# A change to a kernel

A Trainium2 kernel in Tile. Each change is traced through the code before it is run; then its result is given, and at the end why.

## The inputs

From the reference program:

~~~python
D_MODEL = 1024
BATCH = 1
SEQ = 1024
DEPTH = 2
DEC_BATCH = 8
DEC_SEQ = 1
PAST_LEN = 2048
PAGE_SIZE = 128
HEAD_DIM = 64
DILATED_GROUPS = ((128, 1), (512, 4), (2048, 16))
N_DIL = len(DILATED_GROUPS)
HEADS_PER_GROUP = 4
ATT_QKV = N_DIL * HEADS_PER_GROUP * HEAD_DIM
ATT_OUT = HEADS_PER_GROUP * HEAD_DIM
CONV_DIM = D_MODEL - ATT_OUT
CONV_WIDTH = 31
D_IN = 3 * ATT_QKV + 2 * CONV_DIM
D_FF = 4 * D_MODEL
ROT_DIM = HEAD_DIM // 4
ROPE_THETA = 500000.0
BLK = 128
ATT_SCALE = HEAD_DIM ** -0.5
RMS_EPS = 1e-6
LN_EPS = 1e-5
NEG_INF = -1e30
kernel_name = "hybrid_dilated_attn_conformer_decoder_step"
_drawn_inputs = setup_inputs
def setup_inputs(seed: int = 0) -> dict:
    key = jax.random.key(seed)
    ks = jax.random.split(key, 20)
    f32 = jnp.float32
    def nrm(k, shape, scale):
        return jax.random.normal(k, shape, f32) * scale
    def kv_shape(w):
        return (DEPTH, DEC_BATCH, 2, min(w, PAST_LEN), HEADS_PER_GROUP, HEAD_DIM)
    return {
        "x_prompt": nrm(ks[0], (BATCH, SEQ, D_MODEL), 1.0),
        "x_sample": nrm(ks[1], (DEC_BATCH, DEC_SEQ, D_MODEL), 1.0),
        "cache_kv_w128": nrm(ks[2], kv_shape(DILATED_GROUPS[0][0]), 1.0),
        "cache_kv_w512": nrm(ks[3], kv_shape(DILATED_GROUPS[1][0]), 1.0),
        "cache_kv_w2048": nrm(ks[4], kv_shape(DILATED_GROUPS[2][0]), 1.0),
        "state_conv": nrm(ks[5], (DEPTH, DEC_BATCH, CONV_WIDTH - 1, CONV_DIM), 0.5),
        "w_in": nrm(ks[6], (DEPTH, D_MODEL, D_IN), D_MODEL ** -0.5),
        "w_o": nrm(ks[7], (DEPTH, D_MODEL, D_MODEL), D_MODEL ** -0.5),
        "conv_w": nrm(ks[8], (DEPTH, CONV_WIDTH, CONV_DIM), CONV_WIDTH ** -0.5),
        "conv_b": nrm(ks[9], (DEPTH, CONV_DIM), 0.02),
        "conv_ln_g": 1.0 + nrm(ks[10], (DEPTH, CONV_DIM), 0.02),
        "conv_ln_b": nrm(ks[11], (DEPTH, CONV_DIM), 0.02),
        "norm_mix": 1.0 + nrm(ks[12], (DEPTH, D_MODEL), 0.02),
        "norm_ffn": 1.0 + nrm(ks[13], (DEPTH, D_MODEL), 0.02),
        "w_up": nrm(ks[14], (DEPTH, D_MODEL, D_FF), D_MODEL ** -0.5),
        "w_down": nrm(ks[15], (DEPTH, D_FF, D_MODEL), D_FF ** -0.5),
        "norm_final": 1.0 + nrm(ks[16], (D_MODEL,), 0.02),
    }
def setup_inputs(seed=0):
    import zlib
    import numpy as np
    out = dict(_drawn_inputs(seed))
    spreads = {}
    factors = {'conv_ln_g': 3.756, 'conv_ln_b': 4.519, 'norm_final': 8.102, 'norm_ffn': 4.282}
    for name, (base, spread) in spreads.items():
        noise = np.random.default_rng([zlib.crc32(name.encode()), seed]).standard_normal(out[name].shape)
        drawn = base * np.exp(spread * noise) if base else spread * noise
        out[name] = jnp.asarray(drawn.astype(out[name].dtype))
    for name, factor in factors.items():
        out[name] = (out[name] * factor).astype(out[name].dtype)
    return out
~~~

## The kernel

This version passes the check below. Parts that the changes do not touch are left out, as marked.

~~~python
from contextlib import ExitStack, contextmanager, nullcontext
import concourse.bass as bass
import concourse.tile as tile
from concourse import mybir
from concourse._compat import with_exitstack
F32 = mybir.dt.float32
F32R = mybir.dt.float32r
AF = mybir.ActivationFunctionType
ALU = mybir.AluOpType
AX = mybir.AxisListType
PSUM = bass.MemoryType.PSUM
DRAM = bass.MemoryType.DRAM
P = 128
D = 1024
KD = D // P
SEQ = 1024
NB = 8
TOK = SEQ + NB
# ... lines 19 to 21 left out
CD = 768
NCT = CD // P
# ... lines 24 to 27 left out
BANKS = {'mm': 2, 'sc': 2, 'tr': 2, 'pv': 1, 'ln': 1}
# ... lines 29 to 38 left out
TH = TOK // 2
TQ = TH // 2
# ... lines 41 to 48 left out
SCORES_LATER = 600
# ... lines 50 to 79 left out
):
    nc = tc.nc
    const = ctx.enter_context(tc.tile_pool(name="const", bufs=1))
    wp = ctx.enter_context(tc.tile_pool(name="wp", bufs=1))
    xs = ctx.enter_context(tc.tile_pool(name="xs", bufs=1))
    tp = ctx.enter_context(tc.tile_pool(name="tp", bufs=1))
    dp = ctx.enter_context(tc.tile_pool(name="dp", bufs=1, space=DRAM))
    state = {"piece": 0, "next": 0, "bank": 0, "norm": 1, "lent": []}
    def open_banks(name):
        state["scope"] = ExitStack()
        state["ps"] = state["scope"].enter_context(tc.tile_pool(name=name, bufs=1, space=PSUM, reuse_waits="tile"))
# ... lines 91 to 96 left out
    def bank(tag, name):
        return state["ps"].tile([P, 512], F32, tag=tag, name=name, bufs=BANKS[tag])
# ... lines 99 to 108 left out
    def ps_s(name):
        return state["ps"].tile([P, 2, 256], F32, tag="sc", name=name, bufs=2)
    def ps_t(name):
        return state["ps"].tile([P, 4, P], F32, tag="tr", name=name, bufs=2)
    def ps_o(name):
        return state["ps"].tile([P, 4, P], F32, tag="pv", name=name, bufs=1)
# ... lines 115 to 133 left out
    def later(off):
        tc.cur_priority += off
        yield
        tc.cur_priority -= off
    def next_piece():
        with later(-min(PIECE_SOON, tc.cur_priority)):
            return piece()
    def load_piece(i, pool, tag, bufs):
        n = state["piece"]
        state["piece"] = n + 1
        raw = pool.tile([P, 2, 256], F32, tag=tag, name=f"raw{i}", bufs=bufs)
        ld = state["load"] = nc.sync.dma_start(raw, wst[i])
        if copies:
            with tc.issue_after(ld.ins):
# ... lines 148 to 150 left out
    def split_piece(raw, name):
# ... lines 152 to 154 left out
        state["lo"] = nc.vector.tensor_tensor(lo, raw, hi.bitcast(F32), op=ALU.subtract)
        return hi, lo
    def piece():
        i = state["next"]
        state["next"] = i + 1
# ... lines 160 to 171 left out
    for l in range(DEPTH):
        for b in range(NB):
            for kv in range(2):
                for g, (win, _) in enumerate(GROUPS):
                    n = (win - 1) * 256
                    src = caches[g][l, b, kv].rearrange("t h d -> (t h d)")
                    dst = kvs[g][l, b, kv].rearrange("t h d -> (t h d)")
# ... lines 179 to 181 left out
                    for q in range(parts):
                        o = q * rows * step
                        s_ap = src[256 + o:256 + o + rows * step].rearrange("(r c) -> r c", r=rows)
                        d_ap = dst[o:o + rows * step].rearrange("(r c) -> r c", r=rows)
                        copies.append(lambda s_ap=s_ap, d_ap=d_ap: nc.sync.dma_start(d_ap, s_ap))
    class InOrder:
        def __init__(self):
            self.last = None
        def __call__(self, emit):
            with tc.issue_after(self.last.ins) if self.last else nullcontext():
# ... lines 192 to 195 left out
    def big(name, dt=F32):
        return tp.tile([P, TOK], dt, tag="big", name=name, bufs=3)
    def act(k, name):
        return tp.tile([P, TOK], F32, tag="act", name=name, bufs=NCT) if k < NCT else big(name)
    def spare(name):
        return tp.tile([P, TOK], F32, tag="out", name=name, bufs=2)
    def norm_split(xk, gcol, nm, by_chunks=False):
        xh, xl, acc = [], [], None
        for k in range(KD):
            x = xk(k)
            h = xs.tile([P, TOK], F32R, tag="xh", name=f"xh{nm}_{k}", bufs=8)
            lo = xs.tile([P, TOK], F32R, tag="xl", name=f"xl{nm}_{k}", bufs=8)
            for a, b in ((0, CHUNKS[1][0]), (CHUNKS[1][0], TOK)) if k == 0 and by_chunks else ((0, TOK),):
                nc.scalar.activation(h[:, a:b], x[:, a:b], AF.Copy, scale=gcol(k))
                nc.vector.scalar_tensor_tensor(lo[:, a:b], x[:, a:b], gcol(k), h[:, a:b].bitcast(F32), op0=ALU.mult, op1=ALU.subtract)
            xh.append(h)
            xl.append(lo)
            if acc is None:
                acc = tp.tile([P, TOK], F32, tag="acc", name=f"acc{nm}", bufs=1)
            with later(NORM_LATER):
                if k == 0:
                    nc.scalar.activation(acc, x, AF.Square)
                else:
                    sq = spare(f"sq{nm}_{k}")
# ... lines 220 to 223 left out
    def newton(y, v, t):
        nc.vector.scalar_tensor_tensor(t, y, -0.5, y, op0=ALU.mult, op1=ALU.mult)
        nc.vector.tensor_tensor(t, t, v, op=ALU.mult)
        nc.vector.scalar_tensor_tensor(y, t, 1.5, y, op0=ALU.add, op1=ALU.mult)
    def rstd_from(acc, n, eps, nm, tmp, rounds, bank_of=ps_x, more=()):
# ... lines 229 to 231 left out
        for chunks in rounds:
            p = bank_of(f"rs{nm}{chunks[0][0]}")
            at, m = [], 0
            for lo, w in chunks:
# ... lines 236 to 240 left out
                at.append(m)
# ... lines 242 to 244 left out
            nc.vector.tensor_scalar(v, p[:, :m], 1.0 / n, eps, op0=ALU.mult, op1=ALU.add)
# ... lines 246 to 253 left out
    def quarter_sums(p, sq, first=True, last=True):
        m = TH // 4
        for q in range(4):
            state["sum"] = nc.tensor.matmul(p[32 * q:32 * q + 32, 0:m], ones[:, 0:32], sq[:, m * q:m * q + m], start=first, stop=last,
                                            tile_position=(0, 32 * q), skip_group_check=True)
    def rstd_sums(acc, a, nm, p, more=()):
# ... lines 260 to 263 left out
    def power(p, nm):
        m = TH // 4
        r = big(f"rh{nm}")
        v, y, t = (r[:, 130 * j:130 * j + m] for j in range(3))
        nc.vector.tensor_scalar(v, p[:, :m], 1.0 / D, 1e-6, op0=ALU.mult, op1=ALU.add)
# ... lines 269 to 271 left out
    def rstd_spread(y, acc, a, bank_of):
        m = TH // 4
        for c in range(2):
            b = bank_of(f"rbh{a}{c}")
            for q in range(2):
                state["sum"] = nc.tensor.matmul(b[:, m * q:m * q + m], spread[:, 2 * c + q, :], y, start=True, stop=True)
            nc.scalar.activation(acc[:, a + TQ * c:a + TQ * c + TQ], b[:, :TQ], AF.Copy)
# ... lines 279 to 284 left out
    def layer(l, x_dram, xin, last):
        nm = f"L{l}"
        xh, xl, rstd, norm_rest = xin
        with ExitStack() as pa:
# ... lines 289 to 291 left out
            def columns():
                rd = dp.tile([TOK], F32, tag="rd", name=f"rd{nm}", bufs=1)
# ... lines 294 to 306 left out
            with tc.issue_after(state["load"].ins):
# ... lines 308 to 310 left out
            c_t = [None] * NCT
# ... lines 312 to 317 left out
            snew = ap_.tile([NB, 4, 3], F32, tag="snew", name=f"snew{nm}")
            def utmp(name):
                return ap_.tile([P, CW - 1 + SEQ], F32, tag="u", name=name, bufs=2)[:, 0:TOK]
            def fir(l, j, u, c):
                hw = SEQ // 2
                bx = ap_.tile([P, 2, hw + 16], F32, tag="bx", name=f"bx{nm}_{j}", bufs=1)
                b, xs_ = bx[:, 0], bx[:, 1]
                nc.vector.tensor_tensor(xs_[:, 0:hw + 15], u[:, 0:SEQ + 30:2], u[:, 1:SEQ + 30:2], op=ALU.add)
                nc.gpsimd.memset(b[:, 0:1], 0.0)
# ... lines 327 to 339 stand in the diff
                return bx
            def glu(j, pieces):
                gt = big(f"gt{nm}_{j}")
                u = ap_.tile([P, CW - 1 + SEQ], F32, tag="u", name=f"u{nm}_{j}", bufs=2)
                us = ap_.tile([P, NB, CW], F32, tag="us", name=f"us{nm}_{j}", bufs=1)
                nc.sync.dma_start(us[:, :, 0:CW - 1], stateT[l, j])
                nc.gpsimd.memset(u[:, 0:CW - 1], 0.0)
                for f, chunks in ((1, QUARTERS[2:]), (0, QUARTERS[2:]), (1, QUARTERS[:2]), (0, QUARTERS[:2])) if norm_rest and j == 0 \
                        else ((1, CHUNKS), (0, CHUNKS)):
# ... lines 349 to 351 left out
                    for lo, w in chunks:
                        ps.append(ps_mm(f"glu{nm}_{j}{f}{lo}"))
# ... lines 354 to 357 left out
                    for (lo, w), p in zip(chunks, ps):
                        if f == 1:
                            with later(-min(GATE_SOON, tc.cur_priority)):
                                nc.vector.tensor_tensor(gt[:, lo:lo + w], p[:, :w], rstd[:, lo:lo + w], op=ALU.mult)
                        else:
                            wr = min(w, SEQ - lo)
                            nc.vector.scalar_tensor_tensor(u[:, CW - 1 + lo:CW - 1 + lo + wr], p[:, :wr], 0.5, rstd[:, lo:lo + wr],
                                                           op0=ALU.mult, op1=ALU.mult)
                            if w > wr:
                                nc.vector.scalar_tensor_tensor(us[:, :, CW - 1], p[:, wr:w], 0.5, rstd[:, SEQ:],
                                                               op0=ALU.mult, op1=ALU.mult)
                    if f == 1 and chunks[0][0] == 0:
                        nc.scalar.activation(gt, gt, AF.Tanh, scale=0.5)
                nc.vector.scalar_tensor_tensor(u[:, CW - 1:], gt[:, 0:SEQ], 1.0, u[:, CW - 1:], op0=ALU.add, op1=ALU.mult)
                nc.vector.scalar_tensor_tensor(us[:, :, CW - 1], gt[:, SEQ:], 1.0, us[:, :, CW - 1], op0=ALU.add, op1=ALU.mult)
# ... lines 373 to 376 left out
                with later(CONV_LATER):
                    bx = fir(l, j, u, c)
                    tmp = bx.rearrange("p a b -> p (a b)")[:, 0:NB * CW].rearrange("p (b t) -> p b t", b=NB)
                    nc.vector.tensor_tensor(tmp, us, cwt[:, l, j, :].unsqueeze(1).to_broadcast([P, NB, CW]), op=ALU.mult)
                    nc.vector.tensor_reduce(c[:, SEQ:], tmp, axis=AX.X, op=ALU.add)
                    nc.vector.tensor_scalar(c[:, SEQ:], c[:, SEQ:], prow(l, "cb", j), None, op0=ALU.add)
            def proj(pieces, g, f, name):
                z = big(name)
# ... lines 385 to 406 left out
            def kv_out(g, n, kv, h0, nh, src):
                o = kvp[g][l, kv, :, h0:h0 + nh, :].rearrange("t h d -> t (h d)")
                if g == 0:
                    if n == 7:
                        nc.scalar.dma_start(o, src)
                elif g == 1:
                    if n % 2 == 1:
                        nc.scalar.dma_start(o.rearrange("(i q) d -> q i d", q=4)[n // 2], src)
                else:
                    nc.scalar.dma_start(o.rearrange("(c r) d -> r c d", r=16)[2 * n:2 * n + 2], src)
            def v_unit(g, pieces):
                zz = [proj(pieces, g, f, f"zv{nm}_{g}{f}") for f in range(2)]
                vt[g] = []
                for n0 in range(0, 8, 2):
# ... lines 421 to 424 left out
                    for i in range(2):
# ... lines 426 to 429 left out
                        vt[g].append(v)
# ... lines 431 to 434 left out
            def rotary(z, cos, sin, tmp):
                two = lambda a: a.rearrange("p n m (s e) -> p n m s e", s=2)
                nc.vector.tensor_tensor(two(tmp), two(z)[:, :, :, ::-1], two(sin), op=ALU.mult)
                nc.vector.tensor_tensor(z, z, cos, op=ALU.mult)
                nc.vector.tensor_tensor(z, z, tmp, op=ALU.add)
            def spread_q(p, zq):
                for b0 in range(0, NB, 4):
# ... lines 442 to 444 left out
                    nc.vector.tensor_tensor(dq, ident[:NB, b0:b0 + 4].unsqueeze(2).to_broadcast([NB, 4, P]),
                                            zq.unsqueeze(1).to_broadcast([NB, 4, P]), op=ALU.mult)
                    qb = ps_x(f"qb{nm}_{p}{b0}")
                    nc.tensor.matmul(qb, ones[:NB, :], dq.rearrange("b c d -> b (c d)"), start=True, stop=True)
                    nc.vector.tensor_tensor(kc, kc, qb.rearrange("p (b d) -> p b d", b=4), op=ALU.mult)
# ... lines 450 to 452 left out
            def qk_unit(g, p, pieces):
# ... lines 454 to 468 left out
                nc.vector.tensor_tensor(prod, z[:, 0:P], z[:, P:256], op=ALU.mult)
# ... lines 470 to 473 left out
                for half in range(2):
# ... lines 475 to 496 left out
                    qT.append(q)
                return qT, kT
            def attend(g, p, qT, kT):
                if g not in stat:
                    stat[g] = ap_.tile([P, 8, 8], F32, tag="stat", name=f"stat{nm}_{g}", bufs=2)
                o_t = spare(f"O{nm}_{g}{p}")
                O = o_t[:, 0:SEQ]
                for half in range(2):
                    po = ps_o(f"po{nm}_{g}{p}{half}")
                    for n0 in range(4 * half, 4 * half + 4, 2):
                        tiles = []
                        sh = [ps_s(f"s{nm}_{g}{p}{n0}{h}") for h in range(2)]
                        for i in range(2):
                            n = n0 + i
                            blocks = (n - 1, n) if (g == 0 and n > 0) or (g == 1 and n % 2 == 1) else (n,)
                            tiles.append((n, blocks, P * len(blocks)))
# ... lines 513 to 517 left out
                        for i, (n, blocks, w) in enumerate(tiles):
                            sm = ap_.tile([P, 2, 256], F32, tag="sm", name=f"sm{nm}_{g}{p}{n}", bufs=2)
                            sms.append(sm)
# ... lines 521 to 561 left out
                            nc.gpsimd.dma_start(sd.rearrange("(b i q) s -> q b i s", b=2, q=4)[n // 2, n % 2],
                                                stat[g][:, n, :])
                        else:
                            nc.gpsimd.dma_start(sd.rearrange("(c r) s -> r c s", r=16)[2 * n:2 * n + 2], stat[g][:, n, :])
                    nc.gpsimd.dma_start(mst[:, g - 1], sd.rearrange("(n p) s -> p n s", p=P))
            def sample_scores(g):
                dil = GROUPS[g][1]
                for b in range(0, NB, 2):
                    kc = ap_.tile([P, 2, 256], F32, tag="kvc", name=f"kc{nm}_{g}{b}", bufs=2)
                    qb = ap_.tile([P, 2, 256], F32, tag="kvc", name=f"qb{nm}_{g}{b}", bufs=2)
# ... lines 572 to 578 stand in the diff
            mst = ap_.tile([P, 2, 8, 8], F32, tag="mst", name=f"mst{nm}")
            def sample_softmax():
                pt = ps_t(f"sT{nm}")
                for g in range(3):
                    nc.tensor.transpose(pt[:32, g, :], srow[:, g, :], ident)
                sT = ap_.tile([32, 3, P], F32, tag="sm", name=f"sTs{nm}", bufs=2)
                nc.vector.tensor_copy(sT, pt[:32, 0:3, :])
                pn = ps_t(f"pm{nm}")
                nc.tensor.matmul(pn[:32, 0, 0:12], sel_t, snew.rearrange("p h g -> p (h g)"), start=True, stop=True)
                dg = ap_.tile([32, 3, 4], F32, tag="dg", name=f"dm{nm}")
                nc.vector.tensor_tensor(dg, pn[:32, 0, 0:12].rearrange("p (h g) -> p g h", g=3),
                                        sel[:, NB:].unsqueeze(1).to_broadcast([32, 3, 4]), op=ALU.mult)
# ... lines 591 to 595 left out
                nc.vector.tensor_scalar(sm[:, 2:3], sm[:, 0:1], sm[:, 1:2], -ASCALE, op0=ALU.max, op1=ALU.mult)
# ... lines 597 to 600 left out
                nc.vector.tensor_scalar(sT, sT, sm[:, 6:7], None, op0=ALU.mult)
                nc.vector.tensor_scalar(sn, sn, sm[:, 6:7], None, op0=ALU.mult)
# ... lines 603 to 608 left out
                nc.vector.tensor_tensor(dg, sn.unsqueeze(1).to_broadcast([32, 4, 3]),
                                        sel[:, NB:].unsqueeze(2).to_broadcast([32, 4, 3]), op=ALU.mult)
# ... lines 611 to 615 left out
            def sample_values(pk_s, pn_s):
                vacc = []
                for g in range(3):
                    for i in range(2):
# ... lines 620 to 622 left out
                        else:
                            vc = utmp(f"vc{nm}_{g}{i}")[:, 0:SEQ].rearrange("p (b h d) -> p b h d", b=4, h=4)
                            vacc.append(vc)
# ... lines 626 to 628 left out
                        nc.vector.tensor_tensor(v3, v3, pk_s[:, g, 16 * i:16 * i + 16].unsqueeze(2).to_broadcast([P, 16, HD]),
                                                op=ALU.mult)
# ... lines 631 to 633 left out
                for g in range(3):
                    vn = ap_.tile([NB, 4, HD], F32, tag="kvc", name=f"vnew{nm}_{g}", bufs=2)
                    nc.gpsimd.dma_start(vn.rearrange("p h d -> p (h d)"), vdram[g])
                    nc.vector.tensor_tensor(vn, vn, pn_s[:, :, g:g + 1].to_broadcast([NB, 4, HD]), op=ALU.mult)
# ... lines 638 to 650 left out
            def merge(p):
# ... lines 652 to 659 left out
                for g in range(3):
                    nc.vector.tensor_tensor(ww[:, g], top[g], mx, op=ALU.subtract)
                nc.scalar.activation(ww, ww, AF.Exp, scale=-1.0)
                nc.vector.tensor_tensor(dn, ww[:, 0], den[0], op=ALU.mult)
                for g in (1, 2):
                    nc.vector.tensor_tensor(t, ww[:, g], den[g], op=ALU.mult)
                    nc.vector.tensor_tensor(dn, dn, t, op=ALU.add)
                nc.vector.reciprocal(dn, dn)
                for g in range(3):
                    nc.vector.tensor_tensor(ww[:, g], ww[:, g], dn, op=ALU.mult)
                for g in (0, 2, 1):
# ... lines 671 to 675 left out
                    for half in range(2):
# ... lines 677 to 683 left out
                        nc.vector.tensor_tensor(O[:, cs], O[:, cs], pw.rearrange("p a b -> p (a b)"), op=ALU.mult)
                        if g > 0:
                            nc.vector.tensor_tensor(att[p][:, cs], att[p][:, cs], O[:, cs], op=ALU.add)
            def conv_norm():
                acc = tp.tile([P, TOK], F32, tag="acc", name=f"lnacc{nm}", bufs=1)
                nc.vector.tensor_tensor(acc, c_t[0], c_t[1], op=ALU.add)
                for j in range(2, NCT):
                    nc.vector.tensor_tensor(acc, acc, c_t[j], op=ALU.add)
                for lo, w in CHUNKS:
                    p = ps_x(f"mu{nm}_{lo}")
                    nc.tensor.matmul(p[:, :w], ones, acc[:, lo:lo + w], start=True, stop=True)
                    nc.vector.tensor_scalar(acc[:, lo:lo + w], p[:, :w], 1.0 / CD, None, op0=ALU.mult)
                for j in range(NCT):
                    nc.vector.tensor_tensor(c_t[j], c_t[j], acc, op=ALU.subtract)
                for j in range(NCT):
# ... lines 699 to 705 left out
                for j in range(NCT):
                    nc.vector.tensor_tensor(c_t[j], c_t[j], acc, op=ALU.mult)
                    nc.scalar.activation(c_t[j], c_t[j], AF.Silu, scale=prow(l, "lg", j), bias=prow(l, "lb", j))
            state["lent"] = ["mm", "mm", "sc", "sc", "pv", "tr"]
            ready = {}
            for what, *at in STEPS:
                if what in ("g", "v", "qk"):
                    pieces = [early.pop(0) if early else next_piece() for _ in range(4)]
# ... lines 714 to 717 left out
                elif what == "qk":
                    g, p = at
                    if not stat:
                        state["lent"] = ["mm", "pv", "mm", "mm", "pv", "mm"]
# ... lines 722 to 737 left out
            def cat_split(k, src, halves):
                h = xs.tile([P, TOK], F32R, tag="xh", name=f"ch{nm}_{k}", bufs=8)
                lo = xs.tile([P, TOK], F32R, tag="xl", name=f"cl{nm}_{k}", bufs=8)
                if halves:
                    sv = src[:, 0:SEQ].rearrange("p (e n) -> p e n", e=2)
                    hv, lv = (t[:, 0:SEQ].rearrange("p (n e) -> p e n", e=2) for t in (h, lo))
                    nc.scalar.activation(hv, sv, AF.Copy)
                    nc.scalar.activation(h[:, SEQ:], src[:, SEQ:], AF.Copy)
                    nc.vector.tensor_tensor(lv, sv, hv.bitcast(F32), op=ALU.subtract)
                    nc.vector.tensor_tensor(lo[:, SEQ:], src[:, SEQ:], h[:, SEQ:].bitcast(F32), op=ALU.subtract)
                else:
                    nc.scalar.activation(h, src, AF.Copy)
                    nc.vector.tensor_tensor(lo, src, h.bitcast(F32), op=ALU.subtract)
                ch[k], cl[k] = h, lo
            x = []
            def x_again():
                t = act(len(x), f"x{nm}_{len(x)}")
                nc.scalar.dma_start(t, x_dram(len(x)))
                x.append(t)
            for j in range(NCT):
# ... lines 758 to 780 left out
        state["scope"].close()
        with ExitStack() as pb:
# ... lines 783 to 787 left out
            def parts_of(op, name):
                out = []
                for i in range(2):
                    if op in ("t3", "b11", "t2", "t1", "b12"):
                        hl = [xs.tile([P, TOK], F32R, tag=t, name=f"{op}{t}{name}{i}", bufs=8) for t in ("xh", "xl")]
                    else:
                        hl = [bp.tile([P, TOK], F32R, tag=t, name=f"{op}{t}{name}{i}", bufs=6) for t in ("oh", "ol")]
                    out.append(tuple(t.rearrange("p (k t) -> p k t", k=2) for t in hl))
                return out
            def held(ids):
                h, lo = (bp.tile([P, TOK], F32R, tag=t, name=f"{t}w{ids[0]}", bufs=6) for t in ("oh", "ol"))
                out = []
                for j, i in enumerate(ids):
# ... lines 801 to 803 left out
                    nc.vector.tensor_tensor(lv, raw, hv.bitcast(F32), op=ALU.subtract)
                    out.append((hv, lv))
                return out
            def block(out, f, pieces, parts, first, last):
                for q in range(2):
                    for k, (h, lo_t) in enumerate(parts):
                        wh, wl = (t[:, k % 2, P * f:P * f + P] for t in pieces[k // 2])
                        h, lo_t = (t[:, TQ * q:TQ * q + TQ] for t in (h, lo_t))
                        o = out[:, q, 0:TQ]
                        nc.tensor.matmul(o, wh, h, start=first and k == 0, stop=False, skip_group_check=True)
                        nc.tensor.matmul(o, wh, lo_t, start=False, stop=False, skip_group_check=True)
                        state["mm"] = nc.tensor.matmul(o, wl, h, start=False, stop=last and k == len(parts) - 1, skip_group_check=True)
            i0 = state["next"]
            with later(-min(PIECE_SOON, tc.cur_priority)):
                last_un = [piece_at(i) for i in (i0, i0 + 1, i0 + 2)]
                last_att, first_att = piece_at(i0 + 6), piece_at(i0 + 3)
            with later(-min(GROUP_SOON, tc.cur_priority)):
                w_att = [first_att, *held((i0 + 4, i0 + 5)), last_att]
                w0 = {"a11": held((base, base + 1)), "a21": held((base + 4, base + 5))}
            acc = tp.tile([P, TOK], F32, tag="acc", name=f"accf{nm}", bufs=1)
            class Norm:
                def __init__(self, a):
                    self.a, self.sq, self.n = a, [], 0
                def take(self, k):
# ... lines 828 to 834 left out
                    sq = spare(f"sqf{nm}{k}{self.a}")[:, 0:TH]
                    nc.scalar.activation(sq, xk, AF.Square)
                    if self.n > KD - 2 and not self.a:
                        self.sq.append(sq)
# ... lines 839 to 843 left out
                def spread(self):
                    b, m = pair("pa" if self.a else "pb", f"rbf{nm}{self.a}"), TH // 4
                    for q in range(4):
                        state["sum"] = nc.tensor.matmul(b[:, q // 2, m * (q % 2):m * (q % 2) + m], spread[:, q, :], self.y, start=True,
                                                        stop=True, skip_group_check=True)
                    nc.scalar.activation(acc[:, self.a:self.a + TH].rearrange("p (q n) -> p q n", q=2), b[:, :, 0:TQ], AF.Copy)
                def scale(self, ks):
                    for k in ks:
                        xk = x[k][:, self.a:self.a + TH]
                        mm = nc.vector.scalar_tensor_tensor(xk, xk, prow(l, "ffn", k), acc[:, self.a:self.a + TH], op0=ALU.mult, op1=ALU.mult)
# ... lines 854 to 857 left out
            def add_to(k, a, p):
                xo = x[k][:, a:a + TH].rearrange("p (q n) -> p q n", q=2)
                with later(-min(LAST_SOON, tc.cur_priority)):
                    return nc.vector.tensor_tensor(xo, xo, p[:, :, 0:TQ], op=ALU.add)
# ... lines 862 to 886 left out
            def splits(op, src):
                o = ops[op] = parts_of(op, f"U{nm}")
                def split(i):
                    h, lo_t = (t[:, i % 2, :] for t in o[i // 2])
                    nc.scalar.activation(h, src(i), AF.Copy)
                    return nc.vector.tensor_tensor(lo_t, src(i), h.bitcast(F32), op=ALU.subtract)
                return [lambda i=i: split(i) for i in range(4)]
            def split_tokens(op, src):
                for split in splits(op, src):
                    split()
            b11, b12 = (lambda i: x[i][:, 0:TH]), (lambda i: x[i][:, TH:])
            b21, b22 = (lambda i: x[4 + i][:, 0:TH]), (lambda i: x[4 + i][:, TH:])
# ... lines 899 to 901 left out
            projection(1, (norms[0].sums, norms[0].spread),
                       (*scales[4:], *splits("b21", b21), *scales[:4], *splits("b11", b11)))
            with later(-min(GROUP_SOON, tc.cur_priority)):
                w0 |= {"a12": [piece_at(base + 2), piece_at(base + 3)], "a22": [piece_at(base + 6), piece_at(base + 7)]}
            c0 = {}
            def first_chunk(t, beside={}):
                names = ("f11", "f21") if t == 0 else ("f12", "f22")
                out = {}
                o = ("b21", "b11") if t == 0 else ("b22", "b12")
                steps = [(names[i % 2], blk, o[i // 2], f) for i, blk in enumerate(("a12", "a22", "a11", "a21")) for f in range(2)]
                if t == 0:
                    steps = [steps[i] for i in (0, 1, 2, 4, 5, 3, 6, 7)]
                for n, blk, op, f in steps:
                    first = (n, f) not in out
                    if first:
                        out[n, f] = pair("pa" if n[1:2] == "1" else "pb", f"{n}u{nm}{f}")
                    parts = [(h[:, k, :], lo_t[:, k, :]) for h, lo_t in ops[op] for k in range(2)]
                    with tc.issue_after(state["mm"].ins) if t == 0 else nullcontext():
                        block(out[n, f], f, w0[blk], parts, first, not first)
                    if (n, blk, f) in beside:
                        beside[n, blk, f]()
# ... lines 923 to 929 stand in the diff
                        if f:
                            nc.scalar.activation(c0[n], c0[n], AF.Square)
            def tied(emit):
                with tc.issue_after(state["mm"].ins):
                    emit()
                state["mm"] = state["sum"]
            first_chunk(0, {("f11", "a11", 0): lambda: tied(norms[1].sums), ("f11", "a11", 1): lambda: tied(norms[1].spread)})
            order = InOrder()
            scales = [lambda k=k: norms[1].scale((k,)) for k in range(KD)]
            for emit in (*scales[4:], *splits("b22", b22), *scales[:4], *splits("b12", b12)):
                order(emit)
            first_chunk(1)
            o = ops["t2"] = parts_of("t2", f"U{nm}")
            ops["t1"] = None
            for i in range(4):
                nc.vector.tensor_tensor(b11(i), b12(i), b11(i), op=ALU.subtract)
            for i in range(2):
                t2 = big(f"t2{nm}_{i}").rearrange("p (k t) -> p k t", k=2)
                for j in range(2):
                    nc.vector.tensor_tensor(t2[:, j, :], b22(2 * i + j), b11(2 * i + j), op=ALU.subtract)
                nc.scalar.activation(o[i][0], t2, AF.Copy)
                nc.vector.tensor_tensor(o[i][1], t2, o[i][0].bitcast(F32), op=ALU.subtract)
                for j in range(2):
                    nc.vector.tensor_tensor(b21(2 * i + j), b21(2 * i + j), t2[:, j, :], op=ALU.subtract)
            split_tokens("t1", b11)
            for i in range(4):
                nc.vector.tensor_tensor(b12(i), b22(i), b12(i), op=ALU.subtract)
            split_tokens("t3", b12)
            split_tokens("t4", b21)
            def group(name, idx, drain, order=PRODUCTS, beside={}, early=False):
                raw, w = {}, {}
                def load(blk):
                    raw[blk] = [load_piece(idx(blk, i), *((wp, "raw", RAW) if blk == "a12" else (bp, "rawb", 7))) for i in range(2)]
# ... lines 963 to 969 stand in the diff
                    elif step == "s4" and order is LAST:
                        todo = []
                    else:
                        return
                    if (step == "s4") == (order is LAST):
                        todo.append(("s4", "a12", "s2", ALU.subtract))
                    for o, a, b, op in todo:
                        for i in range(2):
                            nc.vector.tensor_tensor(raw[o][i], raw[a][i], raw[b][i], op=op)
                banks = {}
                with later(-min(GROUP_SOON, tc.cur_priority)):
                    for blk in ("a12", "a11", "a21", "a22"):
                        load(blk)
                for blk, op in order:
                    with later(-min(SUMS_SOON if early and blk == "s2" else GROUP_SOON, tc.cur_priority)):
                        sums(blk)
                    with later(-min(GROUP_SOON, tc.cur_priority)):
# ... lines 987 to 989 left out
                    tag, first, last = {"a12": ("d", True, True), "a11": ("a", True, False), "s2": ("a", False, False),
# ... lines 991 to 993 left out
                    for q, f in ((0, 0), (0, 1), (1, 0), (1, 1)) if by_quarters else ((0, 0), (1, 0), (0, 1), (1, 1)):
# ... lines 995 to 999 left out
                        with tc.issue_after(beside["last"][-1].ins) if beside.get("last") else nullcontext():
                            for k in range(4):
                                wh, wl = (t[:, k % 2, P * f:P * f + P] for t in w[k // 2])
                                h, lo_t = (t[:, k % 2, TQ * q:TQ * q + TQ] for t in ops[op][k // 2])
                                o = out[:, q, 0:TQ]
# ... lines 1005 to 1009 left out
                        if by_quarters:
                            with later(-LAST_SOON):
                                beside["ending"](lambda: drain(blk, f, q, out[:, q, 0:TQ]))
                            if (blk, q, f) in beside:
                                beside[blk, q, f]()
                        elif q == 1:
                            with later(-LAST_SOON if order is LAST else 0):
                                drain(blk, f, None, out[:, :, 0:TQ])
# ... lines 1018 to 1020 left out
            fd = [dp.tile([7, P, TOK], F32, tag=f"fd{g}", name=f"fd{nm}_{g}", bufs=1) for g in range(NG)]
            at = {op: i for i, (_, op) in enumerate(PRODUCTS)}
            two = lambda t: t.rearrange("p (f q n) -> p f q n", f=2, q=2)
            def fold(g, c):
                t = {n: big(f"{n}f{nm}_{g}") for n in ("t3", "t2", "t4")}
                t["t1"], t["b11"], t["b21"], t["b22"] = c["f12"], c["f11"], c["f21"], c["f22"]
                for o, a, b in (("t3", "b22", "t1"), ("t1", "t1", "b11"), ("t2", "b22", "t1"), ("t4", "b21", "t2")):
                    nc.vector.tensor_tensor(t[o], t[a], t[b], op=ALU.subtract)
# ... lines 1029 to 1031 left out
            for g in range(1, NG):
                c = {}
                def drain(step, f, _, p, g=g, c=c):
                    def room(n):
                        if f == 0:
                            c[n] = tp.tile([P, TOK], F32, tag="act", name=f"{n}{nm}_{g}", bufs=NCT)
                        return two(c[n])[:, f]
                    def square(n):
                        if f == 1:
                            nc.vector.scalar_tensor_tensor(c[n], c[n], 0.0, c[n], op0=ALU.max, op1=ALU.mult)
# ... lines 1042 to 1045 left out
                    if step == "a12":
                        nc.scalar.activation(room("f11"), p, AF.Copy)
                    elif step == "a11":
                        add("f11")
                    elif step == "s2":
                        nc.scalar.activation(room("f12"), p, AF.Copy)
# ... lines 1052 to 1055 left out
                    elif step == "s4":
                        add("f12")
                    else:
                        nc.scalar.activation(room("f21"), p, AF.Relu)
                        if f == 1:
                            nc.scalar.activation(c["f21"], c["f21"], AF.Square)
                group(f"U{nm}_{g}", lambda blk, i, g=g: base + 16 * g + {"a11": 0, "a12": 2, "a21": 4, "a22": 6}[blk] + i, drain, early=g == 1)
                fold(g, c)
            y = []
            for k in range(KD):
                t = act(k, f"y{nm}_{k}")
                nc.scalar.dma_start(t, x_scr[:, k, :])
                y.append(t)
            for c in range(NG // 2):
                ops.clear()
                for _, op in PRODUCTS:
                    o = ops[op] = parts_of(op, f"D{nm}_{c}")
                    for i in range(2):
                        h, lo_t = o[i]
                        nc.gpsimd.dma_start(lo_t.rearrange("p k t -> p (k t)").bitcast(F32), fd[2 * c + i][at[op]])
                        if op not in ("b22", "t4"):
                            nc.scalar.activation(h, lo_t.bitcast(F32), AF.Copy)
                            nc.vector.tensor_tensor(lo_t, lo_t.bitcast(F32), h.bitcast(F32), op=ALU.subtract)
                def last_operands():
                    for op in ("b22", "t4"):
                        for h, lo_t in ops[op]:
                            nc.scalar.activation(h, lo_t.bitcast(F32), AF.Copy)
                            with tc.issue_after(state["lo"].ins):
                                nc.vector.tensor_tensor(lo_t, lo_t.bitcast(F32), h.bitcast(F32), op=ALU.subtract)
                for u in range(2):
                    def drain(step, f, q, p, u=u):
# ... lines 1087 to 1091 left out
                        for m, t in {"a12": ((0, 0),), "a11": ((0, 0),), "s2": ((0, 1),), "s1": ((1, 1),), "s3": ((1, 1),),
# ... lines 1093 to 1095 left out
                    group(f"D{nm}_{c}{u}", lambda blk, i, c=c, u=u: base + 16 * (2 * c + i) + 8 + 4 * u
                          + {"a11": 0, "a12": 1, "a21": 2, "a22": 3}[blk], drain,
                          *((LAST, last.steps(y, pair)) if c == NG // 2 - 1 and u == 1 else
                            (PRODUCTS, {("s1",): last_operands} if u == 0 else {})))
            state["next"] = base + 16 * NG
        if l < DEPTH - 1:
            open_banks(f"ps{l + 1}")
    early = []
    def first(k):
        t = act(k, f"x0_{k}")
        if k == 0:
            nc.sync.dma_start(t[:, 0:CHUNKS[1][0]], xT[:, k, 0:CHUNKS[1][0]])
            early.append(piece())
# ... lines 1109 to 1111 left out
        if 0 < k < 4:
            early.append(piece())
        return t
    class Last:
        def __init__(self, l):
            self.l = l
        def steps(self, y, pair):
            self.y, self.pair = y, pair
            self.ordered = InOrder()
            self.acc = tp.tile([P, TOK], F32, tag="acc", name=f"accl{self.l}", bufs=1)
            self.begun, self.more = set(), {TH: [], 0: [], TQ: []}
            self.xh, self.xl = {}, {}
            self.beside = b = {"last": [], "mm": None}
            b |= {("s2", 1): self.first, ("s3", 1): lambda: self.second(6), ("s4", 1): lambda: self.second(4), ("a22", 0): self.third, ("a22", 1): self.fourth,
# ... lines 1126 to 1135 left out
        def take(self, k, a, n):
            x, cs = self.y[k][:, a:a + n], slice(a, a + n)
            if self.l < DEPTH - 1:
                g = prow(self.l + 1, "mix", k)
                if k not in self.xh:
                    for t, to in (("xh", self.xh), ("xl", self.xl)):
                        to[k] = xs.tile([P, TOK], F32R, tag=t, name=f"{t}m{self.l + 1}_{k}", bufs=8)
                nc.scalar.activation(self.xh[k][:, cs], x, AF.Copy, scale=g)
                nc.vector.scalar_tensor_tensor(self.xl[k][:, cs], x, g, self.xh[k][:, cs].bitcast(F32), op0=ALU.mult, op1=ALU.subtract)
                nc.sync.dma_start(x_scr[:, k, cs], x)
            if a // TQ in self.begun:
                name = f"sql{self.l}{k}{a}"
                sq = (spare(name) if self.l < DEPTH - 1 else xs.tile([P, TOK], F32, tag="xl", name=name, bufs=8))[:, 0:n]
                nc.scalar.activation(sq, x, AF.Square)
                if a == TH and (self.l == DEPTH - 1 or k < 6) or a == 0 and n == TH and k == 7 and self.l == DEPTH - 1:
                    self.more[a].append(sq)
                elif self.l == DEPTH - 1 and n == TQ:
                    self.more[a].append(sq)
                else:
                    nc.vector.tensor_tensor(self.acc[:, cs], self.acc[:, cs], sq, op=ALU.add)
            else:
                nc.scalar.activation(self.acc[:, cs], x, AF.Square)
                self.begun |= set(range(a // TQ, (a + n) // TQ))
        def out(self, k, a, n):
            cs = slice(a, a + n)
            xc = self.y[k][:, cs]
            self.ordered(lambda: nc.vector.scalar_tensor_tensor(xc, xc, prm[:, DEPTH * NC_L + k:DEPTH * NC_L + k + 1],
                                                                self.acc[:, cs], op0=ALU.mult, op1=ALU.mult))
# ... lines 1164 to 1246 left out
    for l in range(DEPTH):
        src = (lambda k: xT[:, k, :]) if l == 0 else (lambda k: x_scr[:, k, :])
# ... lines 1249 to 1253 left out
def _constants(np):
# ... lines 1255 to 1263 left out
    t2 = 16 * (i % 64)[:, None] + 2 * n[None, :] + (i // 64)[:, None]
# ... lines 1265 to 1273 left out
    return masks, rope, np.ascontiguousarray(rope_s), np.eye(P, dtype=np.float32), sel, np.ascontiguousarray(sel[:, 0:NB].T)
# ... lines 1275 to 1308 left out
def _build(arrays):
# ... lines 1310 to 1312 left out
    ins = [nc.dram_tensor(f"in_{i}_dram", a.shape, mybir.dt.from_np(a.dtype), kind="ExternalInput").ap()
# ... lines 1314 to 1335 left out
~~~

## The check

Each version is built for the chip and then run in the instruction-level simulator with its race detector on. The run must end, and the outputs must be finite and agree with the reference within bounds. A version can fail by a data race, a semaphore race, a deadlock, NaN or inf, wrong values, a read of memory that it has not written, or a refusal by the build. The simulator fills memory that was never written with NaN and refuses most reads of bytes that still belong to an earlier tile. Tile gives a tile its slot at its first write; tiles of one tag take their slots in the order in which the code first writes them, while other ready work may be reordered; a deadlock over slots is found when the kernel is built. The race detector takes semaphore waits and drains, with what follows from them, as order. Queue order serves between TensorE's matmuls and transposes, except in the row-tile case below; on another engine it does not order a compute instruction's write after an earlier compute instruction's read, whatever the distance. It also counts as data races, when nothing orders them, two engines on one PSUM bank and 32-partition quadrant, reads included; two matmuls from different row tiles of one tiling mode into one bank and quadrant; and two Pool instructions in which different Q7 cores both read or both write the same 16 partitions, the cores being counted from each operand's start partition. A wait on an engine's compute instruction covers its earlier compute instructions. Most reads of SBUF or PSUM bytes last written under another tensor's name are refused, padding included.

## Change 1, to the kernel above

~~~diff
--- before.py
+++ after.py
@@ -327,13 +327,14 @@
                 runs = ((c[:, 0:hw], 16, lambda m: u[:, 30 - 2 * m:30 - 2 * m + SEQ:2], lambda m: cwt[:, l, j, 30 - 2 * m:31 - 2 * m]),
                         (b[:, 1:hw + 1], 15, lambda m: u[:, 31 - 2 * m:30 - 2 * m + SEQ:2], lambda m: cwt[:, l, j, 29 - 2 * m:30 - 2 * m]),
                         (c[:, hw:SEQ], 16, lambda m: xs_[:, 15 - m:15 - m + hw], lambda m: hsum[:, l, j, m:m + 1]))
+                steps = state["steps"] = []
                 for (dst, taps, src, tap), bs in zip(runs, (prow(l, "cb", j), None, cb2[:, l, j:j + 1])):
                     if bs is None:
                         nc.scalar.activation(dst, src(0), AF.Copy, scale=tap(0))
                     else:
                         nc.scalar.activation(dst, src(0), AF.Identity, scale=tap(0), bias=bs)
                     for m in range(1, taps):
-                        nc.vector.scalar_tensor_tensor(dst, src(m), tap(m), dst, op0=ALU.mult, op1=ALU.add)
+                        steps.append(nc.vector.scalar_tensor_tensor(dst, src(m), tap(m), dst, op0=ALU.mult, op1=ALU.add))
                 nc.vector.tensor_tensor(c[:, hw:SEQ], c[:, hw:SEQ], c[:, 0:hw], op=ALU.subtract)
                 nc.vector.tensor_tensor(c[:, hw:SEQ], c[:, hw:SEQ], b[:, 1:hw + 1], op=ALU.subtract)
                 nc.vector.tensor_tensor(c[:, 0:hw], c[:, 0:hw], b[:, 0:hw], op=ALU.add)
@@ -572,7 +573,7 @@
                     nc.sync.dma_start(kc, caches[g][l, b:b + 2, 0].rearrange("b (i s) h d -> i s b (h d)", s=dil)[:, 0])
                     nc.gpsimd.dma_start(qb.rearrange("p b d -> p (b d)"),
                                         qdram[g][b:b + 2, :].rearrange("b d -> (b d)").unsqueeze(0).to_broadcast([P, 512]))
-                    with later(SCORES_LATER):
+                    with later(SCORES_LATER), tc.issue_after(state["steps"][5 + 6 * b].ins):
                         nc.vector.tensor_tensor(kc, kc, qb, op=ALU.mult)
                         nc.vector.tensor_reduce(srow[:, g, 4 * b:4 * b + 8], kc.rearrange("p b (h d) -> p (b h) d", d=HD),
                                                 axis=AX.X, op=ALU.add)
@@ -923,7 +924,7 @@
                     if not first:
                         if f == 0:
                             c0[n] = (tp.tile([P, TOK], F32, tag="acc", name=f"f21{nm}_0", bufs=1) if n == "f21" else
-                                     spare(f"f11{nm}_0") if n == "f11" else
+                                     spare(f"f11{nm}_0") if n == "f11" else big(f"f12{nm}_0") if n == "f12" else
                                      tp.tile([P, TOK], F32, tag="act", name=f"{n}{nm}_0", bufs=NCT))
                         o = c0[n].rearrange("p (f q n) -> p f q n", f=2, q=2)[:, f]
                         nc.scalar.activation(o, out[n, f][:, :, 0:TQ], AF.Relu)
@@ -963,7 +964,7 @@
                 def sums(step):
                     if step == "s2":
                         for n in ("s1", "s2"):
-                            t = tp.tile([P, TOK], F32, tag="act", name=f"{n}{name}", bufs=NCT) if early else spare(f"{n}{name}")
+                            t = tp.tile([P, TOK], F32, tag="act", name=f"{n}{name}", bufs=NCT) if early and n == "s2" else spare(f"{n}{name}")
                             raw[n] = [t[:, 512 * i:512 * i + 512].rearrange("p (a b) -> p a b", a=2) for i in range(2)]
                         todo = [("s1", "a21", "a22", ALU.add), ("s2", "s1", "a11", ALU.subtract), ("s3", "a11", "a21", ALU.subtract)]
                         raw["s3"], raw["s4"] = raw["a21"], raw["s2" if order is LAST else "a12"]
~~~

### Trace

1. The hunks in order.
   - `fir` gathers its Vector tap instructions in `state["steps"]`.
   - `sample_scores` adds `tc.issue_after(state["steps"][5 + 6 * b].ins)` around its multiply and reduce on `kc` (tag "kvc") and `srow`.
   - `first_chunk` moves `c0["f12"]` from tag "act" (6 slots) to `big`, tag "big", `bufs=3`, shape [128, 1032] F32 as before.
   - `group`'s `sums` keeps only `s2` in "act" when `early`; `s1` goes to `spare`, tag "out", 2 slots.

2. Is the list index in range? Taps are 16, 15, 16 and `range(1, taps)` gives 15 + 14 + 15 = 44 entries. `range(0, NB, 2)` gives b = 0, 2, 4, 6, hence indices 5, 17, 29, 41; the last is below 44. Whether a `glu` step precedes the first `sample_scores` depends on `STEPS`, which is left out, so that is not decided here.

3. Could the new edge close a loop? The target is a Vector `scalar_tensor_tensor`, and the block traces two Vector instructions, so both get a scheduling edge to an instruction traced earlier. The taps need `u`, `bx` and `c`, all of tiles coded before `kc`; "kvc" slots are handed out in code order. An edge pointing backwards in the code does not let the tap wait for the later multiply. It removes no wait, since data waits on `kc`, `qb` and `srow` still come from the tile accesses.

4. Does `s1` in "out" fit? For group 1 the tag may hold `f11` of group 0, taken by `spare(f"f11{nm}_0")`, plus `s1`: two slots. `raw["s1"]` uses columns 0 to 1023 of 1032, two 512-column pieces, written by the `ALU.add` before `s2` reads them. The shape is what the non-early branch already takes. No fault follows from the printed lines.

5. Who holds "big" when `f12` is first written? `act` reads `tag="act" ... if k < NCT else big(name)` with NCT = 768 / 128 = 6. `x_again` calls `act(len(x), ...)`, and the FFN uses `x[k]` for k up to 7: `norms[1].scale((k,)) for k in range(KD)`. So `x[6]` and `x[7]` occupy two of the three "big" slots. The norm's `rh` tile, if taken by `power`, holds `y`, last read by the spread matmuls, which precede the scaling that `first_chunk(1)`'s operands need; that slot is then free.

6. First trip: `first_chunk(1)` drains `f12`, f = 0, with `nc.scalar.activation(o, ..., AF.Relu)`. The code order within the tag puts `f12` next, and it takes the third slot. "big" is now `x[6]`, `x[7]`, `f12`: full.

7. Next in code: `t2 = big(f"t2{nm}_{i}")` for i = 0, first written by `tensor_tensor(t2[:, j, :], b22(2 * i + j), b11(2 * i + j), ...)`. It needs a slot. Which of the three can be released?
   - `x[6]` is `b21(2)`/`b22(2)` and `x[7]` is `b21(3)`/`b22(3)`. Trip i = 1 reads `b22(2)`, `b22(3)` into `t2_1` and rewrites `b21(2)`, `b21(3)`; then `b12(i) = b22(i) - b12(i)` and `split_tokens("t4", b21)` read them. All of these accesses belong to the tiles' lifetimes, and `t2_1` is coded after `t2_0`.
   - `f12` is kept for `fold`, where `t["t1"] = c["f12"]` and the first read is `t3 = b22 - t1`. There `t3` is itself `big(f"t3f...")`, coded after both `t2` tiles, so its first write cannot precede `t2_0`'s.

   The line calling `fold` for group 0 is left out, but `fold` is defined after the `t2` loop and needs the group's four drained outputs, so the call cannot come earlier.

8. Could `t2_0` overtake `f12` in the tag? No: first writes within one tag follow the code, so `f12` goes first even if its matmuls finish late. If they finish late, `t2_0` simply waits behind it.

9. Was this a hazard before the edit? With `f12` in "act" the three slots were `x[6]`, `x[7]` and one rotating slot: `t2_0`, released after its split and the two `b21` subtractions, then `t2_1`. After that the `x` tiles come free. The moved tile takes precisely that rotating slot.

10. Weighing: steps 2 to 4 give no certain fault. Steps 5 to 7 give a closed circle: `t2_0` waits for `x[6]`, `x[7]` or `f12`; the first two wait for `t2_1`, the third for `t3f`, and both of those wait for `t2_0`. It does not depend on timing, and the build's slot allocation meets it in layer 0 before anything can run. The forecast is a deadlock over tag "big".

Verdict before the run: it deadlocks (chance of passing: 4 in 100).

### Result

The version deadlocked.

~~~text
DeadlockException: Deadlock detected!
Tile raw109_7492 (needed by I-7493, InstDMACopy from kernel.py::145) is waiting for a slot of tag 'rawb' of pool 'B0' (bufs=7); all of that tag's slots are held by raw108_7490, raw92_7026, raw93_7028, raw96_7031, raw97_7033, raw98_7036, raw99_7038.
Tile raw111_7487 (needed by I-7488, InstDMACopy from kernel.py::145) is waiting for a slot of tag 'raw' of pool 'wp' (bufs=3); all of that tag's slots are held by raw110_7485, raw94_7021, raw95_7024.
Tile t2L0_0_6945 (needed by I-6946, InstTensorTensor from kernel.py::950) is waiting for a slot of tag 'big' of pool 'tp' (bufs=3); all of that tag's slots are held by f12L0_0_6857, xL0_6_5445, xL0_7_5447.
Tile f22L0_0_6909 (needed by I-6910, InstActivation from kernel.py::930) is waiting for a slot of tag 'act' of pool 'tp' (bufs=6); all of that tag's slots are held by xL0_0_5403, xL0_1_5411, xL0_2_5419, xL0_3_5427, xL0_4_5435, xL0_5_5443.
Tile pdUL0_10_7049 (needed by I-7050, InstMatmult from kernel.py::1006) is waiting for a slot of tag 'pb' of pool 'pf0' (bufs=2); all of that tag's slots are held by f22uL00_6783, f22uL01_6808.
If the tiles on a line above must be live at the same time, raise bufs= for their tag or give some of them another tag.
  line 1325, in kernel: nc = _build(arrays)
  line 1317, in _build: with tile.TileContext(nc, schedule_with_timeline_sim=True) as tc:
~~~

## Trying a fix

Steps 5 to 7 found it: on the third message line, t2L0_0_6945 waits for "big" (bufs=3), held by f12L0_0_6857, xL0_6_5445 and xL0_7_5447. The t2 tiles need a rotating slot outside "big"; tag "out", beside f11, supplies one and keeps the moved f12.

~~~diff
--- before.py
+++ after.py
@@ -946,5 +946,5 @@
                 nc.vector.tensor_tensor(b11(i), b12(i), b11(i), op=ALU.subtract)
             for i in range(2):
-                t2 = big(f"t2{nm}_{i}").rearrange("p (k t) -> p k t", k=2)
+                t2 = spare(f"t2{nm}_{i}").rearrange("p (k t) -> p k t", k=2)
                 for j in range(2):
                     nc.vector.tensor_tensor(t2[:, j, :], b22(2 * i + j), b11(2 * i + j), op=ALU.subtract)
~~~

"out" has two slots: f11 keeps one until fold, while t2_0, t2_1 and later s1 take turns in the other. The shape is unchanged, so no space is added. x[6] and x[7] can then leave "big". The main risk is fold's t4, which likely needs f12's slot after t1 is stored; that store should not depend on t4. Left-out uses of "out" or an edge in fold could still close another circle, but a pass is more probable. Chance of passing: 80 in 100.

The patched version passed the check.

The run confirms that with `t2` in "out" the slots can be handed out and the check passes; the patched version was not run on a chip. The patch cures the fault and keeps `f12` in "big". It gives up room in "out": `s1` of group 1 now shares with the `t2` tiles the slot that `f11` leaves. The hunks passed together, so none is proven alone. The forecast's remark on the store of `t1` rests on left-out lines.

## Why change 1 failed

The rule comes from Tile: first writes of one tag follow code order, and once all slots of the tag are held, a tile coded later gets one only when a holder's last use is over. If every holder's last use waits for that tile, the build reports the cycle. Before the change `f12` stood in "act", so both `t2` tiles could pass in turn through the slot of "big" that the residual tiles left free.

On a chip. The build stops while the instructions are being ordered, so no program exists and nothing reaches a chip.

The trace in hindsight. Steps 5 to 7 decided it, and they hold.

In step 7 the "first read" is the first one within `fold`. `nc.scalar.activation(c0[n], c0[n], AF.Square)` in `first_chunk` reads `f12` earlier, but that does not free the slot, because `fold` still reads it later.

Step 2 left open whether `fir` runs before `sample_scores`, resting on `STEPS`, which is left out; the patched version built and passed with those lines in place. Step 5's release of `rh` is borne out by the list of holders.

To carry over. When a long-lived tile moves to another tag, list who holds that tag's slots at its first write, and check that each tile coded later in the tag can get a slot, either a free one or that of a holder whose last use does not wait for that tile.
